# A change to a kernel

A Trainium2 kernel in raw Bass. Each change is traced through the code before it is run; then its result is given, and at the end why.

## The inputs

From the reference program:

~~~python
D_MODEL = 1024
BATCH = 1
SEQ = 1024
DEPTH = 2
DEC_BATCH = 8
DEC_SEQ = 8
PAST_LEN = 8192
PAGE_SIZE = 128
HEAD_DIM = 64
A_WIDTH = D_MODEL // 4
B_WIDTH = D_MODEL // 2
C_WIDTH = D_MODEL - A_WIDTH - B_WIDTH
A_HEADS = A_WIDTH // HEAD_DIM
B_HEADS = B_WIDTH // HEAD_DIM
B_KV_HEADS = B_HEADS // 2
C_HEADS = C_WIDTH // HEAD_DIM
MIX_WIDTH = A_WIDTH + B_WIDTH + C_WIDTH
IDX_HEADS = 8
IDX_DIM = 64
TOPK_MAX = 256
Q_BLOCK = 128
ROT_DIM = HEAD_DIM // 4
ROPE_THETA = 500000.0
MLSTM_CHUNK = 64
DECAY_LORA = 64
AAA_LORA = 64
GATE_LORA = 128
RWKV_LN_EPS = 64e-5
NORM_EPS = 1e-6
D_FF = ((8 * D_MODEL + 767) // 768) * 256
A_SPLITS = (A_WIDTH, A_WIDTH, A_WIDTH, A_WIDTH, 2 * A_HEADS)
B_SPLITS = (B_WIDTH, B_KV_HEADS * HEAD_DIM, B_KV_HEADS * HEAD_DIM,
            IDX_HEADS * IDX_DIM, IDX_DIM, IDX_HEADS)
C_SPLITS = (C_WIDTH, C_WIDTH, C_WIDTH, DECAY_LORA, AAA_LORA, GATE_LORA)
A_PROJ = sum(A_SPLITS)
B_PROJ = sum(B_SPLITS)
C_PROJ = sum(C_SPLITS)
~~~

The reference program's inputs, by name, type and shape:

~~~text
x_prompt: float32 [1, 1024, 1024]
x_sample: float32 [8, 8, 1024]
cache_k: float32 [2, 640, 128, 4, 64]
cache_v: float32 [2, 640, 128, 4, 64]
cache_idx_k: float32 [2, 640, 128, 64]
state_mlstm_C: float32 [2, 8, 4, 64, 64]
state_mlstm_n: float32 [2, 8, 4, 64]
state_mlstm_m: float32 [2, 8, 4]
state_rwkv_shift: float32 [2, 8, 1024]
state_rwkv_S: float32 [2, 8, 4, 64, 64]
page_table: int32 [8, 64]
norm_mix: float32 [2, 1024]
w_in: float32 [2, 1024, 3664]
mlstm_gate_b: float32 [2, 8]
mlstm_norm: float32 [2, 256]
rwkv_mu: float32 [2, 1024]
rwkv_w0: float32 [2, 256]
rwkv_w2: float32 [2, 64, 256]
rwkv_a0: float32 [2, 256]
rwkv_a2: float32 [2, 64, 256]
rwkv_g2: float32 [2, 128, 256]
rwkv_k_k: float32 [2, 256]
rwkv_k_a: float32 [2, 256]
rwkv_r_k: float32 [2, 4, 64]
rwkv_ln_w: float32 [2, 256]
rwkv_ln_b: float32 [2, 256]
w_out: float32 [2, 1024, 1024]
norm_ffn: float32 [2, 1024]
w_gate: float32 [2, 1024, 2816]
w_up: float32 [2, 1024, 2816]
w_down: float32 [2, 2816, 1024]
norm_final: float32 [1024]
~~~

## The kernel

This version passes the check below. Parts that the changes do not touch are left out, as marked.

~~~python
from contextlib import ExitStack
import math
import numpy as np
import concourse.bass as bass
from concourse import mybir
F32 = mybir.dt.float32
U32 = mybir.dt.uint32
I32 = mybir.dt.int32
BF16 = mybir.dt.bfloat16
ALU = mybir.AluOpType
ACT = mybir.ActivationFunctionType
AX = mybir.AxisListType.X
P = 128
# ... lines 14 to 21 left out
TILES = NT + 1
ROWS = TILES * P
HD = 64
# ... lines 25 to 29 left out
CH = 4
CW = 256
# ... lines 32 to 65 left out
    def sem(self, name):
        s = self.nc.alloc_semaphore(name=f"{name}_{self.nc.next_id()}")
        self.sems.append(s)
        return s
# ... lines 70 to 79 left out
    def __init__(self, eng, sem, base=0):
        self.eng, self.sem, self.base, self.n = eng, sem, base, 0
# ... lines 82 to 106 left out
def stage_front(nc, l, io, sc, const):
# ... lines 108 to 145 left out
    with Stage(nc) as st:
# ... lines 147 to 152 left out
        cs = st.sb("cs", [P, TILES, 2, 8])
# ... lines 154 to 179 left out
        one = st.sb("one", [P, 1])
# ... lines 181 to 190 left out
        ident, masks = const["ident"], const["masks"]
        pair, below = masks[:, HALVES, :], masks[:, SECOND_HALF, :]
        (g_loaded, ws_loaded, angles, sumsq, root, normed, xT_psum, nT_ready, chunk_done, chunk_out, rotated, turned, turned_out, chain_s, fixed) = (st.sem(n) for n in (
# ... lines 194 to 204 left out
        with nc.Block() as block:
            @block.sync
            def _(sp):
# ... lines 208 to 290 left out
                sp.dma_start(cs[:, :, :, :].rearrange("p t a b -> p t (a b)"), io["rope"].rearrange("(t p) n -> p t n", p=P)).then_inc(angles, 16)
# ... lines 292 to 501 left out
            def _(dve):
                chain = Chain(dve, chain_s)
# ... lines 504 to 511 left out
                def rotate(u):
# ... lines 513 to 517 left out
                    cos = cs[:, t, 0:1, :].to_broadcast([P, nh, 8])
                    sin = cs[:, t, 1:2, :].to_broadcast([P, nh, 8])
# ... lines 520 to 555 left out
                def lay_queries():
# ... lines 557 to 559 left out
                    for f in range(2):
# ... lines 561 to 564 left out
                        ins = dve.tensor_tensor(dst, masks[r, PICK:PICK + 1, f * DT:(f + 1) * DT].to_broadcast([HD, GROUP, DT]),
# ... lines 566 to 586 left out
                def select(k):
                    if k == 0:
                        dve.wait_ge(placed, PIECES + 1)
                        dve.memset(s[NS:P, HALF:], STRUCK_OUT)
                        chain(dve.tensor_tensor(s[0:NS, HALF:], s[0:NS, HALF:], masks[0:NS, CAUSAL_QK8, 0:NS], ALU.add))
# ... lines 592 to 656 left out
def stage_mlstm(nc, l, io, sc, const):
    H1 = HD + 1
    CHAINED = 21
    def group(seqs, W, tiles, row0, tag):
        G, L = seqs, W // seqs
        with Stage(nc) as st:
# ... lines 663 to 755 left out
            def body(i):
                S_ = st.sem
# ... lines 758 to 761 left out
                kw_r, st_p, chain_s, ms_r, rt_r, og_e, y_r = S_("kw_ready"), S_("state_psum"), S_("dve_chain"), S_("ms"), S_("root"), S_("og_exp"), S_("y_ready")
# ... lines 763 to 772 left out
                with nc.Block() as block:
                    @block.sync
                    def _(sp):
# ... lines 776 to 779 left out
                        for t in range(T):
                            sp.wait_ge(y_r, t + 2)
# ... lines 782 to 787 left out
                    def _(pe):
                        def tile(t, b_):
                            at, a = counts(t), a_s[b_]
                            pe.wait_ge(y_r, t + 1)
# ... lines 792 to 805 left out
                            mask = const["masks"][0:W, CAUSAL_ST if G == 1 else CAUSAL_ST8, 0:W]
# ... lines 807 to 846 left out
                    def _(act):
                        def tile(t, b_):
                            at, a = counts(t), a_s[b_]
                            act.wait_ge(y_r, t + 1)
# ... lines 851 to 868 left out
                    def _(dve):
                        def tile(t, b_):
                            at, a = counts(t), a_s[b_]
                            chain = Chain(dve, chain_s, CHAINED * t)
# ... lines 873 to 876 left out
                            if G > 1:
# ... lines 878 to 883 left out
                                for hh in range(AH):
                                    dve.tensor_tensor(vm[0:W, hh, :, :], v1[0:W, hh, :].unsqueeze(1).to_broadcast([W, G, H1]),
                                                      const["masks"][0:W, SEQ_OF, 0:G].unsqueeze(2).to_broadcast([W, G, H1]), ALU.mult)
# ... lines 887 to 955 left out
                            dve.tensor_tensor(yo[b_][0:W, :], og[0:W, 1, :], h[0:W, :, :].rearrange("p h d -> p (h d)"), ALU.mult).then_inc(y_r, 1)
                            assert T == 1 or chain.n == CHAINED
                        dve.memset(yo[0][:, :], 0.0).then_inc(y_r, 1)
# ... lines 959 to 997 left out
def stage_rwkv(nc, l, io, sc, const):
    CHAINED = 30
    def group(seqs, W, tiles, row0, tag):
        G = seqs
        C = CHUNK if G == 1 else DT
        NC = W // C
        NG = 1 if G == 1 else G
        levels = int(math.log2(C))
        m_strict, m_incl = (STRICT64, INCL64) if G == 1 else (STRICT8, INCL8)
        with Stage(nc) as st:
# ... lines 1008 to 1012 left out
            ST = st.sb("ST", [HD, CH, NG, HD])
            nat = st.sb("S_natural", [HD, NG, CH, HD])
# ... lines 1015 to 1026 left out
            dc = st.sb("chunk_decay", [HD, CH, NC])
# ... lines 1028 to 1032 left out
            til = st.sb("tilde", [P, 4, CW])
# ... lines 1034 to 1043 left out
            sa = st.sb("sa", [P, CH, HD])
# ... lines 1045 to 1051 left out
            masks = const["masks"]
            def hw(t, W_=W):
                return t[0:W_, 0:CH * W].rearrange("p (h t) -> p h t", h=CH)
            def hv(t, n=W):
                return t[0:n, 0:CH * HD].rearrange("p (h v) -> p h v", h=CH)
            def mask4(k):
                return masks[0:W, k:k + 1, 0:W].to_broadcast([W, CH, W])
# ... lines 1059 to 1062 left out
            with nc.Block() as block:
# ... lines 1064 to 1080 left out
                def _(dve):
                    dve.memset(wa2[:, :], 0.0).then_inc(zeroed, 1)
                    if G == 1:
                        dve.memset(ST[:, :, :, :], 0.0).then_inc(copied, 1)
                    else:
                        dve.memset(gm[:, :, :, :, :], 0.0).then_inc(copied, 1)
                        for bb in range(G):
                            dve.wait_ge(turned, bb + 1)
                            dve.tensor_copy(ST[:, :, bb, :], hv(bk[bb % 2], HD)).then_inc(copied, 1)
# ... lines 1090 to 1101 left out
            def body(i):
                S_ = st.sem
# ... lines 1104 to 1106 left out
                Mn_r, Y_p, Y_r, X_p, X_r = (S_(n) for n in ("level_mask", "Y_psum", "Y_ready", "X_psum", "X_ready"))
                U_p, U_r, W_p, W_r, sa_p, sa_r, S_p, S_r, y_p = (S_(n) for n in ("U_psum", "U_ready", "W_psum", "W_ready", "sa_psum", "sa_ready", "S_psum", "S_ready", "y_psum"))
                var_r, std_r, y_r, chain_s, msk_r = (S_(n) for n in ("var", "std", "y_ready", "dve_chain", "masked"))
                x_loaded, stored = ([st.sem(f"{n}{b}") for b in range(2)] for n in ("x_loaded", "stored"))
                added = ((lora_o, 2), (til_r, 4), (tT_p, 4), (tT_r, 4), (prod, 5), (prod_r, 5), (Mn_r, levels - 1), (Y_p, levels - 1), (Y_r, levels - 1),
                         (X_p, 2 * levels - 3), (X_r, 2 * levels - 1), (W_p, 2), (W_r, 2), (sa_p, NC), (sa_r, NC), (S_p, NC), (S_r, NC))
# ... lines 1113 to 1119 left out
                with nc.Block() as block:
                    @block.sync
                    def _(sp):
# ... lines 1123 to 1127 left out
                        for t in range(T):
                            sp.wait_ge(y_r, t + 2)
# ... lines 1130 to 1134 left out
                    def _(act):
                        def tile(t, b):
                            at, x = counts(t), xs[b]
                            act.wait_ge(y_r, t + 1)
# ... lines 1139 to 1155 left out
                            act.activation(dc[:, :, :], bk[4][0:HD, 0:CH * NC].rearrange("p (h c) -> p h c", h=CH), ACT.Exp).then_inc(dc_r, 1)
# ... lines 1157 to 1159 left out
                            act.wait_ge(var_r, at(var_r, 1))
                            act.activation(sm[0:W, 5, :], sm[0:W, 4, :], ACT.Sqrt, bias=const["lneps"][0:W, 0:1], scale=1.0 / HD).then_inc(std_r, 1)
                        each_tile(act, tile)
                    @block.tensor
                    def _(pe):
                        def tile(t, b):
                            at, x = counts(t), xs[b]
                            pe.wait_ge(y_r, t + 1)
# ... lines 1168 to 1175 left out
                            pe.matmul(bk[3][0:W, 0:CW], masks[0:W, m_incl, 0:W], ld[0:W, :], start=True, stop=True).then_inc(cum_p, 1)
                            which = masks[0:W, CHUNK_OF if G == 1 else SEQ_OF, 0:NC]
                            for hh in range(CH):
                                ins = pe.matmul(bk[4][0:HD, hh * NC:(hh + 1) * NC], ld[0:W, hh * HD:(hh + 1) * HD], which, start=True, stop=True)
                            ins.then_inc(dc_p, 1)
                            for n, b_ in enumerate((5, 6, 7, 0)):
                                pe.wait_ge(til_r, at(til_r, n + 1))
                                for hh in range(CH):
                                    ins = pe.transpose(bk[b_][0:HD, hh * W:(hh + 1) * W], til[0:W, n, hh * HD:(hh + 1) * HD], ident[0:W, 0:W])
# ... lines 1185 to 1191 left out
                            for j in range(1, levels):
                                pe.wait_ge(X_r, at(X_r, 2 * j))
                                pe.wait_ge(Mn_r, at(Mn_r, j))
                                for hh in range(CH):
                                    ins = pe.matmul(bk[7][0:W, hh * W:(hh + 1) * W], Mn[0:W, hh, :], X[0:W, hh, :], start=True, stop=True)
                                ins.then_inc(Y_p, 1)
                                pe.wait_ge(Y_r, at(Y_r, j))
                                if j == 1:
                                    pe.wait_ge(dc_r, at(dc_r, 1))
                                if j < levels - 1:
                                    for hh in range(CH):
                                        ins = pe.matmul(bk[0][0:W, hh * W:(hh + 1) * W], XT[0:W, hh, :], Y[0:W, hh, :], start=True, stop=True)
                                    ins.then_inc(X_p, 1)
                                for hh in range(CH):
                                    ins = pe.matmul(bk[4][0:W, hh * W:(hh + 1) * W], Y[0:W, hh, :], XT[0:W, hh, :], start=True, stop=True)
                                ins.then_inc(X_p, 1)
# ... lines 1208 to 1211 left out
                            ins.then_inc(U_p, 1)
                            pe.wait_ge(X_r, at(X_r, 2 * levels - 1))
                            for hh in range(CH):
                                ins = pe.matmul(bk[3][0:HD, hh * W:(hh + 1) * W], til[0:W, 0, hh * HD:(hh + 1) * HD], XT[0:W, hh, :], start=True, stop=True)
                            ins.then_inc(W_p, 1)
                            pe.wait_ge(U_r, at(U_r, 1))
                            for hh in range(CH):
                                ins = pe.matmul(bk[2][0:W, hh * HD:(hh + 1) * HD], XT[0:W, hh, :], U[0:W, hh, :], start=True, stop=True)
                            ins.then_inc(W_p, 1)
                            pe.wait_ge(W_r, at(W_r, 2))
                            if G == 1:
                                for c in range(NC):
                                    cs = slice(c * C, (c + 1) * C)
                                    if c:
                                        pe.wait_ge(S_r, at(S_r, c))
                                    for hh in range(CH):
                                        ins = pe.matmul(bk[5][cs, hh * HD:(hh + 1) * HD], GT[:, hh, cs], ST[:, hh, 0, :], start=True, stop=True)
                                    ins.then_inc(sa_p, 1)
                                    for hh in range(CH):
                                        pe.matmul(bk[6][cs, hh * HD:(hh + 1) * HD], tT[:, 3, hh, cs], ST[:, hh, 0, :], start=True, stop=True)
                                    pe.wait_ge(sa_r, at(sa_r, c + 1))
                                    for hh in range(CH):
                                        pe.matmul(bk[7][0:HD, hh * HD:(hh + 1) * HD], til[cs, 1, hh * HD:(hh + 1) * HD], sa[cs, hh, :], start=True, stop=False)
                                        ins = pe.matmul(bk[7][0:HD, hh * HD:(hh + 1) * HD], til[cs, 2, hh * HD:(hh + 1) * HD],
                                                        x[cs, 2 * CW + hh * HD:2 * CW + (hh + 1) * HD], start=False, stop=True)
                                    ins.then_inc(S_p, 1)
                            else:
                                pe.wait_ge(msk_r, at(msk_r, 1))
                                for hh in range(CH):
                                    for bb in range(NG):
                                        ins = pe.matmul(bk[5][0:W, hh * HD:(hh + 1) * HD], gm[:, 0, hh, bb, :], ST[:, hh, bb, :], start=(bb == 0), stop=(bb == NG - 1))
                                ins.then_inc(sa_p, 1)
                                for hh in range(CH):
                                    for bb in range(NG):
                                        pe.matmul(bk[6][0:W, hh * HD:(hh + 1) * HD], gm[:, 1, hh, bb, :], ST[:, hh, bb, :], start=(bb == 0), stop=(bb == NG - 1))
                                pe.wait_ge(sa_r, at(sa_r, 1))
                                pe.wait_ge(msk_r, at(msk_r, 2))
                                for hh in range(CH):
                                    for k in range(2):
                                        ins = pe.matmul(bk[(7, 4, 1, 2)[hh]][0:HD, :], til[0:W, 1 + k, hh * HD:(hh + 1) * HD],
                                                        sm_v[0:W, k, hh, :, :].rearrange("p g v -> p (g v)"), start=(k == 0), stop=(k == 1))
                                ins.then_inc(S_p, 1)
                            for hh in range(CH):
                                pe.matmul(bk[0][0:W, hh * HD:(hh + 1) * HD], MT[0:W, 1, hh, :], sa[0:W, hh, :], start=True, stop=False)
                                ins = pe.matmul(bk[0][0:W, hh * HD:(hh + 1) * HD], MT[0:W, 2, hh, :], V(hh), start=False, stop=True)
                            ins.then_inc(y_p, 1)
                        each_tile(pe, tile)
                    @block.vector
                    def _(dve):
                        def tile(t, b):
                            at, x = counts(t), xs[b]
                            chain = Chain(dve, chain_s, CHAINED * t)
# ... lines 1264 to 1292 left out
                            dve.scalar_tensor_tensor(out=til[R_, 0, :], in0=kk[R_, :], scalar=-1.0, in1=ex[R_, 2, :], op0=ALU.mult, op1=ALU.mult).then_inc(til_r, 1)
                            dve.tensor_tensor(til[R_, 1, :], zz[R_, 0:CW], ex[R_, 1, :], ALU.mult).then_inc(til_r, 1)
                            dve.tensor_tensor(til[R_, 2, :], ck[R_, :], ex[R_, 1, :], ALU.mult).then_inc(til_r, 1)
                            dve.tensor_tensor(til[R_, 3, :], x[R_, 0:CW], ex[R_, 0, :], ALU.mult).then_inc(til_r, 1)
                            dve.wait_ge(prod, at(prod, 1))
                            chain(dve.tensor_copy(LT[R_, :, :], hw(bk[1])))
                            dve.tensor_tensor(Mn[R_, :, :], LT[R_, :, :], mask4(LEVEL_ST + 1), ALU.mult).then_inc(Mn_r, 1)
                            chain(dve.tensor_tensor(XT[R_, :, :], LT[R_, :, :], mask4(LEVEL_ST), ALU.mult))
                            idb = ident[0:W, 0:W].unsqueeze(1).to_broadcast([W, CH, W])
                            dve.tensor_tensor(XT[R_, :, :], XT[R_, :, :], idb, ALU.add).then_inc(X_r, 1)
                            dve.wait_ge(prod, at(prod, 2))
                            chain(dve.tensor_tensor(X[R_, :, :], hw(bk[2]), mask4(LEVEL_TS), ALU.mult))
                            dve.tensor_tensor(X[R_, :, :], X[R_, :, :], idb, ALU.add).then_inc(X_r, 1)
                            for j in range(1, levels):
# ... lines 1307 to 1311 left out
                                dve.wait_ge(Y_p, at(Y_p, j))
                                dve.tensor_copy(Y[R_, :, :], hw(bk[7])).then_inc(Y_r, 1)
                                if j < levels - 1:
                                    dve.tensor_tensor(Mn[R_, :, :], LT[R_, :, :], mask4(LEVEL_ST + j + 1), ALU.mult).then_inc(Mn_r, 1)
                                    dve.wait_ge(X_p, at(X_p, 2 * j))
                                    dve.tensor_tensor(X[R_, :, :], hw(bk[0]), X[R_, :, :], ALU.add).then_inc(X_r, 1)
                                else:
                                    dve.wait_ge(X_p, at(X_p, 2 * j - 1))
                                dve.tensor_tensor(XT[R_, :, :], hw(bk[4]), XT[R_, :, :], ALU.add).then_inc(X_r, 1)
                            dve.wait_ge(U_p, at(U_p, 1))
                            dve.tensor_copy(U[R_, :, :], hv(bk[1])).then_inc(U_r, 1)
                            dve.wait_ge(W_p, at(W_p, 1))
                            dve.tensor_copy(GT[:, :, :], hw(bk[3], HD)).then_inc(W_r, 1)
                            dve.wait_ge(W_p, at(W_p, 2))
                            dve.tensor_copy(Wv[R_, :, :], hv(bk[2])).then_inc(W_r, 1)
                            dve.wait_ge(W_r, at(W_r, 2))
                            if G == 1:
                                for c in range(NC):
                                    cs = slice(c * C, (c + 1) * C)
                                    dve.wait_ge(sa_p, at(sa_p, c + 1))
                                    dve.tensor_tensor(sa[cs, :, :], bk[5][cs, 0:CW].rearrange("p (h v) -> p h v", h=CH), Wv[cs, :, :], ALU.add).then_inc(sa_r, 1)
                                    dve.wait_ge(S_p, at(S_p, c + 1))
                                    chain(dve.tensor_tensor(ST[:, :, 0, :], hv(bk[7], HD), ST[:, :, 0, :], ALU.add))
                                    dve.tensor_tensor(ST[:, :, 0, :], ST[:, :, 0, :], dc[:, :, c:c + 1].to_broadcast([HD, CH, HD]), ALU.mult).then_inc(S_r, 1)
                            else:
# ... lines 1337 to 1341 left out
                                seqm = masks[0:W, SEQ_OF, 0:NG].unsqueeze(2).to_broadcast([W, NG, HD])
                                dve.wait_ge(sa_p, at(sa_p, 1))
                                dve.tensor_tensor(sa[R_, :, :], hv(bk[5]), Wv[R_, :, :], ALU.add).then_inc(sa_r, 1)
                                dve.wait_ge(sa_r, at(sa_r, 1))
                                for hh in range(CH):
                                    dve.tensor_tensor(sm_v[R_, 0, hh, :, :], sa[R_, hh, :].unsqueeze(1).to_broadcast([W, NG, HD]), seqm, ALU.mult)
                                    ins = dve.tensor_tensor(sm_v[R_, 1, hh, :, :], x[R_, 2 * CW + hh * HD:2 * CW + (hh + 1) * HD].unsqueeze(1).to_broadcast([W, NG, HD]), seqm, ALU.mult)
                                ins.then_inc(msk_r, 1)
                                dve.wait_ge(S_p, at(S_p, 1))
                                for hh in range(CH):
                                    chain(dve.tensor_tensor(ST[:, hh, :, :], bk[(7, 4, 1, 2)[hh]][0:HD, :].rearrange("p (g v) -> p g v", v=HD), ST[:, hh, :, :], ALU.add))
                                    dve.tensor_tensor(ST[:, hh, :, :], ST[:, hh, :, :], dc[:, hh, :].unsqueeze(2).to_broadcast([HD, NG, HD]), ALU.mult)
                            dve.wait_ge(y_p, at(y_p, 1))
                            chain(dve.tensor_copy(y[R_, :, :], hv(bk[6])))
                            chain(dve.tensor_tensor(y[R_, :, :], hv(bk[0]), y[R_, :, :], ALU.add))
# ... lines 1357 to 1361 left out
                            dve.tensor_reduce(sm[R_, 4, :], yq[R_, :, :], AX, ALU.add).then_inc(var_r, 1)
                            dve.wait_ge(std_r, at(std_r, 1))
# ... lines 1364 to 1370 left out
                            dve.tensor_tensor(yo[b][R_, :, :], y[R_, :, :], h4(gg[R_, :]), ALU.mult).then_inc(y_r, 1)
                            assert T == 1 or chain.n == CHAINED
                        dve.memset(yo[0][:, :, :], 0.0).then_inc(y_r, 1)
# ... lines 1374 to 1382 left out
            stored = st.sem("stored")
            with nc.Block() as block:
                @block.tensor
                def _(pe):
                    for bb in range(NG):
                        if bb >= 2:
                            pe.wait_ge(copied, bb - 1)
                        for k in range(CH):
                            ins = pe.transpose(bk[bb % 2][0:HD, k * HD:(k + 1) * HD], ST[:, k, bb, :], ident[0:HD, 0:HD])
                        ins.then_inc(turned, 1)
                @block.vector
                def _(dve):
                    for bb in range(NG):
                        dve.wait_ge(turned, bb + 1)
                        dve.tensor_copy(nat[:, bb, :, :], hv(bk[bb % 2], HD)).then_inc(copied, 1)
                @block.sync
                def _(sp):
                    sp.wait_ge(copied, NG)
                    for bb in range(NG):
                        sp.dma_start(layer(io[tag + "_rwkv_S"], l)[bb].rearrange("h v k -> v h k"), nat[:, bb]).then_inc(stored, 16)
                    sp.wait_ge(stored, 16 * NG)
    group(DB, NS, 1, SEQ, "s")
def interleave(*costs):
    done = [0.0] * len(costs)
    at = [0] * len(costs)
    total = [sum(c) for c in costs]
    order = []
    while any(n < len(c) for n, c in zip(at, costs)):
        w = min((w for w in range(len(costs)) if at[w] < len(costs[w])), key=lambda w: done[w] / total[w])
        done[w] += costs[w][at[w]]
        at[w] += 1
        order.append(w)
    return order
def walk(order, *strands):
    for w in order:
        next(strands[w])
    for s in strands:
        assert next(s, None) is None
# ... lines 1421 to 1427 stand in the diff
    wa2 = st.sb("wa2", [P, 2 * CW])
    g2 = st.sb("g2", [P, CW])
    ST = st.sb("ST", [HD, CH, HD])
    xs = [st.sb(f"pc_tile{b}", [P, C_PROJ]) for b in range(2)]
    pvs = [st.sb(f"prev_tile{b}", [P, C_PROJ]) for b in range(2)]
    yo = [st.sb(f"y_out{b}", [P, CH, HD]) for b in range(2)]
    dl = st.sb("delta", [P, C_PROJ])
    nat = dl[0:HD, 0:CH * HD].rearrange("p (h v) -> p h v", h=CH)
    lg = st.sb("lora_in", [P, 2, P])
    lT = st.sb("lora_T", [P, 2, W])
    sg = st.sb("sig", [P, 2, CW])
    zz = st.sb("z", [P, 2 * CW])
    ld = st.sb("log_decay", [P, CW])
    gg = st.sb("g_gate", [P, CW])
    ex = st.sb("expo", [P, 3, CW])
    ce = st.sb("cum_excl", [P, CW])
    dc = st.sb("chunk_decay", [HD, CH, NC])
    kk = st.sb("kk", [P, CW])
    tt = st.sb("tmp", [P, CW])
    ck = st.sb("k_new", [P, CW])
    sm = st.sb("small", [P, 10, CH])
    bon = st.sb("bonus", [P, CH])
    til = st.sb("tilde", [P, 4, CW])
    tT = st.sb("tilde_T", [HD, 4, CH, W])
    LT = st.sb("LT", [P, CH, W])
    MT = st.sb("M_T", [P, 3, CH, W])
    X = st.sb("X", [P, CH, W])
    XT = st.sb("XT", [P, CH, W])
    Y = st.sb("Yl", [P, CH, W])
    Mn = st.sb("Mn", [P, CH, W])
    U = st.sb("U", [P, CH, HD])
    Wv = st.sb("Wv", [P, CH, HD])
    GT = st.sb("GT", [HD, CH, W])
    sa = st.sb("sa", [P, CH, HD])
    y = st.sb("y", [P, CH, HD])
    yq = tt[:, :].rearrange("p (h v) -> p h v", h=CH)
    ident, masks = const["ident"], const["masks"]
    (loaded, zeroed, shifted, lora_in, lora_p, lora_T, lora_o, g_out, z_r, sig_r, ld_r, cum_p, ce_r, exp_r, dc_p, dc_r, ss_r, nrm_r, til_r, tT_p, tT_r, prod, prod_r) = (st.sem(n) for n in (
        "rw_loaded", "rw_zeroed", "shifted", "lora_in", "lora_T_psum", "lora_T", "lora_out", "g_out", "z_ready", "sig_ready", "ld_ready", "cum_psum", "cum_excl", "exp_ready", "dc_psum", "dc_ready",
        "ss", "norm", "tilde", "tilde_T_psum", "tilde_T", "product", "product_out"))
    (Mn_r, Y_p, Y_r, X_p, X_r, U_p, U_r, W_p, W_r, sa_p, sa_r, S_p, S_r, y_p, y0_r, var_r, std_r, y_r, chain_s, S_turned, S_nat, S_stored) = (st.sem(n) for n in (
        "level_mask", "Y_psum", "Y_ready", "X_psum", "X_ready", "U_psum", "U_ready", "W_psum", "W_ready", "sa_psum", "sa_ready", "S_psum", "S_ready", "y_psum", "y_copied", "var", "std", "rw_y_ready", "rw_dve_chain",
        "S_turned", "S_natural", "S_stored"))
    x_loaded, stored = ([st.sem(f"rw_{n}{b}") for b in range(2)] for n in ("x_loaded", "stored"))
# ... lines 1472 to 1479 stand in the diff
        return at
    def hw(t, n=P):
        return t[0:n, 0:CH * W].rearrange("p (h t) -> p h t", h=CH)
    def hv(t, n=P):
        return t[0:n, 0:CH * HD].rearrange("p (h v) -> p h v", h=CH)
    def mask4(k):
        return masks[:, k:k + 1, :].to_broadcast([P, CH, W])
    def sync(sp):
        def load(t):
            b = t % 2
            sp.dma_start(xs[b][:, :], sc["pc"][t * P:(t + 1) * P, :]).then_inc(x_loaded[b], 16)
            sp.dma_start(pvs[b][:, :], sc["prev"][t * P:(t + 1) * P, :]).then_inc(x_loaded[b], 16)
        one = lambda n: layer(io[n], l)[0, :] if len(io[n].shape) == 2 else layer(io[n], l).rearrange("a b -> (a b)")
        load(0)
        for dst, src in ((vec["mu"][:, :], "rwkv_mu"), (vec["wa0"][:, 0:CW], "rwkv_w0"), (vec["wa0"][:, CW:2 * CW], "rwkv_a0"),
                         (vec["k_k"][:, :], "rwkv_k_k"), (vec["k_a"][:, :], "rwkv_k_a"), (vec["r_k"][:, :], "rwkv_r_k"),
                         (vec["ln_w"][:, :], "rwkv_ln_w"), (vec["ln_b"][:, :], "rwkv_ln_b")):
            sp.dma_start(dst, all_rows(one(src))).then_inc(loaded, 16)
        sp.dma_start(g2[:, :], layer(io["rwkv_g2"], l)).then_inc(loaded, 16)
        sp.wait_ge(zeroed, 1)
        sp.dma_start(wa2[0:HD, 0:CW], layer(io["rwkv_w2"], l)).then_inc(loaded, 16)
        sp.dma_start(wa2[HD:P, CW:2 * CW], layer(io["rwkv_a2"], l)).then_inc(loaded, 16)
        load(1)
        for t in range(NT):
            for k in range(STEPS):
                if k == 2 and t:
                    sp.wait_ge(y_r, t)
                    sp.dma_start(sc["y"][(t - 1) * P:t * P, AW + BW:D], yo[(t - 1) % 2][:, :, :].rearrange("p h d -> p (h d)")).then_inc(stored[(t - 1) % 2], 16)
                    if t + 1 < NT:
                        load(t + 1)
                yield
        sp.wait_ge(y_r, NT)
        sp.dma_start(sc["y"][(NT - 1) * P:NT * P, AW + BW:D], yo[(NT - 1) % 2][:, :, :].rearrange("p h d -> p (h d)")).then_inc(stored[(NT - 1) % 2], 16)
        sp.wait_ge(S_nat, 1)
        sp.dma_start(layer(io["p_rwkv_S"], l)[0].rearrange("h v k -> v h k"), nat[:, :, :]).then_inc(S_stored, 16)
        sp.wait_ge(S_stored, 16)
        for b in range(2):
            sp.wait_ge(stored[b], 8 * NT)
        yield
    def scalar(act):
        for t in range(NT):
            at, x = counts(t), xs[t % 2]
            act.wait_ge(y_r, t)
# ... lines 1523 to 1543 left out
            act.activation(dc[:, :, :], bk[0][0:HD, 0:CH * NC].rearrange("p (h c) -> p h c", h=CH), ACT.Exp).then_inc(dc_r, 1)
# ... lines 1545 to 1552 left out
            for j in range(1, levels):
                act.wait_ge(Y_p, at(Y_p, j))
                act.activation(Y[:, :, :], hw(bk[2]), ACT.Copy).then_inc(Y_r, 1)
                yield
                yield
            act.wait_ge(U_p, at(U_p, 1))
            act.activation(U[:, :, :], hv(bk[1]), ACT.Copy).then_inc(U_r, 1)
            act.wait_ge(W_p, at(W_p, 1))
            act.activation(GT[:, :, :], hw(bk[3], HD), ACT.Copy).then_inc(W_r, 1)
            yield
            act.wait_ge(W_p, at(W_p, 2))
            act.activation(Wv[:, :, :], hv(bk[2]), ACT.Copy).then_inc(W_r, 1)
            yield
            for k in range(2 * NC):
                yield
            act.wait_ge(S_p, at(S_p, NC))
            act.activation(y[:, :, :], hv(bk[0]), ACT.Copy).then_inc(y0_r, 1)
            yield
            yield
            act.wait_ge(var_r, at(var_r, 1))
            act.activation(sm[:, 5, :], sm[:, 4, :], ACT.Sqrt, bias=const["lneps"][:, 0:1], scale=1.0 / HD).then_inc(std_r, 1)
# ... lines 1574 to 1576 left out
    def tensor(pe):
# ... lines 1578 to 1581 left out
        for t in range(NT):
# ... lines 1583 to 1586 left out
            pe.wait_ge(y_r, t)
# ... lines 1588 to 1600 left out
            pe.matmul(bk[3][:, 0:CW], masks[:, INCL64, :], ld[:, :], start=True, stop=True).then_inc(cum_p, 1)
            each(lambda hh: bk[0][0:HD, hh * NC:(hh + 1) * NC], lambda hh: ld[:, hh * HD:(hh + 1) * HD], lambda hh: masks[:, CHUNK_OF, 0:NC]).then_inc(dc_p, 1)
            yield
            yield
            for n, b_ in enumerate((1, 2, 3, 0)):
# ... lines 1606 to 1609 left out
                    pe.wait_ge(dc_r, at(dc_r, 1))
                for hh in range(CH):
                    ins = pe.transpose(bk[b_][0:HD, hh * W:(hh + 1) * W], til[:, n, hh * HD:(hh + 1) * HD], ident[:, :])
                ins.then_inc(tT_p, 1)
                if n % 2:
                    yield
            pe.wait_ge(tT_r, at(tT_r, 4))
            for n, (b_, a_, c_) in enumerate(((1, 1, 0), (2, 0, 1), (3, 2, 0), (0, 1, 3), (1, 2, 3))):
                if n == 4:
                    pe.wait_ge(Mn_r, at(Mn_r, 1))
                each(cols(b_), lambda hh: tT[:, a_, hh, :], lambda hh: tT[:, c_, hh, :]).then_inc(prod, 1)
                if n in (1, 3, 4):
                    yield
            for j in range(1, levels):
                pe.wait_ge(X_r, at(X_r, 2 * j))
                pe.wait_ge(Mn_r, at(Mn_r, j))
                each(cols(2), lambda hh: Mn[:, hh, :], lambda hh: X[:, hh, :]).then_inc(Y_p, 1)
                yield
                pe.wait_ge(Y_r, at(Y_r, j))
                if j == 1:
                    pe.wait_ge(prod_r, at(prod_r, 2))
                if j < levels - 1:
                    each(cols(3), lambda hh: XT[:, hh, :], lambda hh: Y[:, hh, :]).then_inc(X_p, 1)
                each(cols(0), lambda hh: Y[:, hh, :], lambda hh: XT[:, hh, :]).then_inc(X_p, 1)
                yield
            pe.wait_ge(prod_r, at(prod_r, 3))
            each(vals(1), lambda hh: MT[:, 0, hh, :], V).then_inc(U_p, 1)
            pe.wait_ge(X_r, at(X_r, 2 * levels - 1))
            each(cols(3, HD), lambda hh: til[:, 0, hh * HD:(hh + 1) * HD], lambda hh: XT[:, hh, :]).then_inc(W_p, 1)
            yield
            pe.wait_ge(U_r, at(U_r, 1))
            each(vals(2), lambda hh: XT[:, hh, :], lambda hh: U[:, hh, :]).then_inc(W_p, 1)
            yield
            pe.wait_ge(W_r, at(W_r, 2))
            for c in range(NC):
                cs = slice(c * C, (c + 1) * C)
                if c or t:
                    pe.wait_ge(S_r, at(S_r, c))
# ... lines 1648 to 1659 stand in the diff
                pe.matmul(bk[2][:, hh * HD:(hh + 1) * HD], MT[:, 1, hh, :], sa[:, hh, :], start=True, stop=False)
                ins = pe.matmul(bk[2][:, hh * HD:(hh + 1) * HD], MT[:, 2, hh, :], V(hh), start=False, stop=True)
            ins.then_inc(y_p, 1)
            yield
            yield
            yield
            yield
        pe.wait_ge(S_r, NC * NT)
        pe.wait_ge(y_r, NT)
        for k in range(CH):
            ins = pe.transpose(bk[0][0:HD, k * HD:(k + 1) * HD], ST[:, k, :], ident[0:HD, 0:HD])
        ins.then_inc(S_turned, 1)
        yield
    def vector(dve):
        h4 = lambda t: t.rearrange("p (h d) -> p h d", d=HD)
        bc = lambda t: t.unsqueeze(2).to_broadcast([P, CH, HD])
        idb = ident[:, :].unsqueeze(1).to_broadcast([P, CH, W])
        dve.memset(wa2[:, :], 0.0).then_inc(zeroed, 1)
        dve.memset(ST[:, :, :], 0.0).then_inc(zeroed, 1)
        dve.wait_ge(zeroed, 2)
        dve.wait_ge(loaded, 16 * N_LOADED)
        for t in range(NT):
            at, b, x = counts(t), t % 2, xs[t % 2]
            chain = Chain(dve, chain_s, CHAINED * t)
            dve.wait_ge(x_loaded[b], 32 * (t // 2 + 1))
            chain(dve.tensor_tensor(dl[:, :], pvs[b][:, :], x[:, :], ALU.subtract))
            chain(dve.tensor_tensor(dl[:, :], dl[:, :], vec["mu"][:, :], ALU.mult))
            dve.tensor_tensor(x[:, :], x[:, :], dl[:, :], ALU.add).then_inc(shifted, 1)
            yield
            dve.wait_ge(shifted, at(shifted, 1))
            chain(dve.tensor_tensor(kk[:, :], x[:, CW:2 * CW], vec["k_k"][:, :], ALU.mult))
            chain(dve.tensor_tensor(tt[:, :], kk[:, :], kk[:, :], ALU.mult))
            dve.tensor_reduce(sm[:, 0, :], h4(tt[:, :]), AX, ALU.add).then_inc(ss_r, 1)
            yield
            dve.wait_ge(lora_o, at(lora_o, 1))
            dve.tensor_tensor(zz[:, :], bk[1][:, :], vec["wa0"][:, :], ALU.add).then_inc(z_r, 1)
            yield
            dve.wait_ge(sig_r, at(sig_r, 1))
# ... lines 1698 to 1711 left out
            dve.scalar_tensor_tensor(out=til[:, 0, :], in0=kk[:, :], scalar=-1.0, in1=ex[:, 2, :], op0=ALU.mult, op1=ALU.mult).then_inc(til_r, 1)
            dve.tensor_tensor(til[:, 1, :], zz[:, 0:CW], ex[:, 1, :], ALU.mult).then_inc(til_r, 1)
            yield
            dve.tensor_tensor(til[:, 2, :], ck[:, :], ex[:, 1, :], ALU.mult).then_inc(til_r, 1)
            dve.tensor_tensor(til[:, 3, :], x[:, 0:CW], ex[:, 0, :], ALU.mult).then_inc(til_r, 1)
            yield
            dve.wait_ge(prod, at(prod, 1))
            chain(dve.tensor_copy(LT[:, :, :], hw(bk[1])))
            dve.tensor_tensor(Mn[:, :, :], LT[:, :, :], mask4(LEVEL_ST + 1), ALU.mult).then_inc(Mn_r, 1)
            chain(dve.tensor_tensor(XT[:, :, :], LT[:, :, :], mask4(LEVEL_ST), ALU.mult))
            dve.tensor_tensor(XT[:, :, :], XT[:, :, :], idb, ALU.add).then_inc(X_r, 1)
            yield
            dve.wait_ge(prod, at(prod, 2))
            chain(dve.tensor_tensor(X[:, :, :], hw(bk[2]), mask4(LEVEL_TS), ALU.mult))
            dve.tensor_tensor(X[:, :, :], X[:, :, :], idb, ALU.add).then_inc(X_r, 1)
            yield
            for n, (b_, mk) in enumerate(((3, STRICT64), (0, INCL64))):
                dve.wait_ge(prod, at(prod, 3 + n))
                dve.tensor_tensor(MT[:, n, :, :], hw(bk[b_]), mask4(mk), ALU.mult).then_inc(prod_r, 1)
            yield
            for j in range(1, levels):
                if j == 1:
                    dve.wait_ge(prod, at(prod, 5))
                    dve.tensor_tensor(MT[:, 2, :, :], hw(bk[1]), mask4(INCL64), ALU.mult).then_inc(prod_r, 1)
                dve.wait_ge(Y_p, at(Y_p, j))
                if j < levels - 1:
                    dve.tensor_tensor(Mn[:, :, :], LT[:, :, :], mask4(LEVEL_ST + j + 1), ALU.mult).then_inc(Mn_r, 1)
                yield
                if j < levels - 1:
                    dve.wait_ge(X_p, at(X_p, 2 * j - 1))
                    dve.tensor_tensor(X[:, :, :], hw(bk[3]), X[:, :, :], ALU.add).then_inc(X_r, 1)
                    dve.wait_ge(X_p, at(X_p, 2 * j))
                else:
                    dve.wait_ge(X_p, at(X_p, 2 * j - 1))
                dve.tensor_tensor(XT[:, :, :], hw(bk[0]), XT[:, :, :], ALU.add).then_inc(X_r, 1)
                yield
            yield
            chain(dve.tensor_tensor(tt[:, :], x[:, 0:CW], ck[:, :], ALU.mult))
            chain(dve.tensor_tensor(tt[:, :], tt[:, :], vec["r_k"][:, :], ALU.mult))
            chain(dve.tensor_reduce(bon[:, :], h4(tt[:, :]), AX, ALU.add))
            yield
            dve.wait_ge(W_r, at(W_r, 2))
            for c in range(NC):
                cs = slice(c * C, (c + 1) * C)
                dve.wait_ge(sa_p, at(sa_p, c + 1))
# ... lines 1757 to 1764 stand in the diff
            dve.wait_ge(y0_r, at(y0_r, 1))
            chain(dve.tensor_tensor(y[:, :, :], hv(bk[2]), y[:, :, :], ALU.add))
            yield
            chain(dve.tensor_reduce(sm[:, 6, :], y[:, :, :], AX, ALU.add))
            chain(dve.tensor_scalar(sm[:, 7, :], sm[:, 6, :], -1.0 / HD, None, ALU.mult))
            chain(dve.tensor_tensor(y[:, :, :], y[:, :, :], bc(sm[:, 7, :]), ALU.add))
            yield
            chain(dve.tensor_tensor(dl[:, 0:CW].rearrange("p (h d) -> p h d", d=HD), y[:, :, :], y[:, :, :], ALU.mult))
            dve.tensor_reduce(sm[:, 4, :], h4(dl[:, 0:CW]), AX, ALU.add).then_inc(var_r, 1)
            yield
            dve.wait_ge(std_r, at(std_r, 1))
            chain(dve.reciprocal(sm[:, 8, :], sm[:, 5, :]))
            chain(dve.tensor_tensor(y[:, :, :], y[:, :, :], bc(sm[:, 8, :]), ALU.mult))
            chain(dve.tensor_tensor(y[:, :, :], y[:, :, :], h4(vec["ln_w"][:, :]), ALU.mult))
            chain(dve.tensor_tensor(y[:, :, :], y[:, :, :], h4(vec["ln_b"][:, :]), ALU.add))
            chain(dve.tensor_tensor(y[:, :, :], y[:, :, :], yq[:, :, :], ALU.add))
            dve.wait_ge(g_out, at(g_out, 1))
            if t >= 2:
                dve.wait_ge(stored[b], 16 * (t // 2))
            dve.tensor_tensor(yo[b][:, :, :], y[:, :, :], h4(gg[:, :]), ALU.mult).then_inc(y_r, 1)
            assert chain.n == CHAINED, chain.n
            yield
        dve.wait_ge(S_turned, 1)
        dve.tensor_copy(nat[:, :, :], hv(bk[0], HD)).then_inc(S_nat, 1)
        yield
    tile = [4.0, 2.0, 2.0, 2.0, 3.0, 2.0, 2.0, 3.5, 2.5, 2.5] + [2.5, 3.0] * (levels - 1) + [2.5, 2.5] + [2.0, 2.5] * NC + [2.5, 2.0, 2.0, 3.0]
    assert len(tile) == STEPS
    return tile * NT + [2.0], sync, scalar, tensor, vector
def dsa_strand(nc, st, l, io, sc, const, bk):
    FIRST = TOPK // P
    TOPPED = list(range(FIRST, NT))
    NTOP = len(TOPPED)
    BITS = 31
    width = lambda i: (i + 1) * P
    off = {i: sum(width(j) for j in TOPPED if j < i) for i in TOPPED}
    ALL = sum(width(i) for i in TOPPED)
    STRUCK = -3e38
    NDVE = NTOP // 2
# ... lines 1803 to 1824 left out
    one = st.sb("one", [P, 1])
    bit = st.sb("bit", [P, BITS], I32)
    bit_f = st.sb("bit_value", [P, BITS])
    sums = st.sb("sign_sums", [P, NACT])
# ... lines 1829 to 1837 left out
    ident, masks = const["ident"], const["masks"]
    po, pt = bk[3], bk[2]
    loaded, k_loaded, idx_p, idx_r, idx_used, s_p, s_r, mx_r, x_r, p_r, pt_p, pt_r, o_p, o_r, cand_r, signed, chain_s = (st.sem(n) for n in (
# ... lines 1841 to 1988 left out
    def vector(dve):
        chain = Chain(dve, chain_s)
        part = lambda t, i: t[:, off[i]:off[i] + width(i)]
        def weigh(n):
# ... lines 1993 to 2001 left out
            if h == IH - 1:
                last = acc[:, off[i] + i * P:off[i] + width(i)]
                chain(dve.tensor_tensor(last, last, masks[:, CAUSAL_QK, :], ALU.add))
# ... lines 2005 to 2086 left out
        for n in range(len(IDX)):
            weigh(n)
            if n == len(IDX) - 1:
                dve.memset(early[:, 0:P], 0.0)
                chain(dve.tensor_copy(early[:, P:2 * P], masks[:, CAUSAL_QK, :]))
# ... lines 2092 to 2147 left out
        bk = [st.ps(f"bank{n}", [P, 512]) for n in range(8)]
# ... lines 2149 to 2168 left out
def attend_strand(nc, st, l, io, sc, const, bk):
# ... lines 2170 to 2219 left out
    ident, masks = const["ident"], const["masks"]
    (loaded, t_loaded, zeroed, turned_c, parted, pick_r, found_p, found_u, k_ready, bias_p, biased, q_r, kt_p, kt_r, qk, mx_r, e_r, pT_p, pd_r, v_used, o_p, y_r, chain_s) = (st.sem(n) for n in (
# ... lines 2222 to 2234 left out
    def sync(sp):
# ... lines 2236 to 2251 left out
        for j in range(JOBS):
            if j - 1 in out_at:
                u = out_at[j - 1]
                sp.wait_ge(y_r, u + 1)
# ... lines 2256 to 2271 left out
    def tensor(pe):
# ... lines 2273 to 2289 left out
        def begin(g):
# ... lines 2291 to 2293 left out
            pe.matmul(pb, masks[0:NS, ROWS_OF + g, :], const["new_bias"][:, :], start=True, stop=True).then_inc(bias_p, 1)
# ... lines 2295 to 2313 left out
        def value(m):
            u, i = m // BATCHES, m % PER
            out = bk[4][0:R, 0:KW]
            if m % BATCHES == 0:
                pe.wait_ge(pd_r, u + 1)
                if u:
                    pe.wait_ge(y_r, u)
# ... lines 2321 to 2366 left out
    def vector(dve):
        chain = Chain(dve, chain_s)
# ... lines 2369 to 2434 left out
        def finish(u):
# ... lines 2436 to 2438 left out
            chain(dve.tensor_tensor(om[:, :, :], pO, masks[:, KV_OF, 0:KVH].unsqueeze(2).to_broadcast([R, KVH, HD]), ALU.mult))
# ... lines 2440 to 2442 left out
            dve.tensor_scalar(o[b][:, :], osum[:, :], mx[b][:, 3:4], None, ALU.mult).then_inc(y_r, 1)
# ... lines 2444 to 2472 left out
def mlstm_strand(nc, st, l, io, sc, const, bk):
# ... lines 2474 to 2476 left out
    CHAINED = 18
# ... lines 2478 to 2521 left out
    ident, masks, ones = const["ident"], const["masks"], const["ones"]
    (loaded, made, gates, gates_T, absd, exped, logged, rows_s, rows_e, dd, cols_p, dec_p, cols_r, dec_r, k_p, q_p, k_r, q_r, og_e, ub_r) = (st.sem(n) for n in (
        "ml_loaded", "ml_made", "gates", "gates_T", "absd", "exped", "logged", "rows", "rows_exp", "dec_diag", "cols_psum", "dec_psum", "cols_ready", "dec_ready", "k_psum", "q_psum", "k_ready", "q_ready", "og_exp", "u_blocks_ready"))
    (v_r, u_p, E_r, s_p, s_r, kw_r, it_p, t1_r, in_p, nd_r, st_p, c_r, ms_r, rt_r, y_r, chain_s, turned, natural, st_stored) = (st.sem(n) for n in (
        "v_ready", "u_psum", "decay_ready", "ms_psum", "ms_ready", "kw_ready", "inter", "inter_ready", "intra", "nd_ready", "state_psum", "state_ready", "ms", "root", "ml_y_ready", "ml_dve_chain", "ml_turned", "ml_natural", "ml_state_stored"))
    a_loaded, stored = ([st.sem(f"ml_{n}{b_}") for b_ in range(2)] for n in ("a_loaded", "stored"))
    def sync(sp):
# ... lines 2529 to 2534 left out
        for t in range(NT):
            for k in range(STEPS):
                if k == 1 and t:
                    sp.wait_ge(y_r, t)
# ... lines 2539 to 2542 left out
        sp.wait_ge(y_r, NT)
# ... lines 2544 to 2553 left out
    def tensor(pe):
        for t in range(NT):
# ... lines 2556 to 2595 left out
            pe.matmul(pU, ident[:, :], masks[:, CAUSAL_ST:CAUSAL_ST + 1, :].to_broadcast([P, AH, W]), start=False, stop=True).then_inc(u_p, 1)
# ... lines 2597 to 2626 left out
    def scalar(act):
        for t in range(NT):
# ... lines 2629 to 2632 left out
            act.wait_ge(y_r, t)
# ... lines 2634 to 2661 left out
    def vector(dve):
# ... lines 2663 to 2667 left out
        for t in range(NT):
            b_, a = t % 2, a_s[t % 2]
            chain = Chain(dve, chain_s, CHAINED * t)
# ... lines 2671 to 2747 left out
            dve.tensor_tensor(yo[b_][:, :], og[:, 1, :], h[:, :, :].rearrange("p h d -> p (h d)"), ALU.mult).then_inc(y_r, 1)
            dve.wait_ge(c_r, t + 1)
            assert chain.n == CHAINED, chain.n
# ... lines 2751 to 2760 left out
        bk = [st.ps(f"bank{n}", [P, 512]) for n in range(8)]
# ... lines 2762 to 2780 left out
def stage_mix_out(nc, l, io, sc, const, nT):
    def turned_here(t):
        return range(KT) if t == NT else (0, 1, 6, 7)
    with Stage(nc) as st:
# ... lines 2785 to 2795 left out
        w_loaded, g_loaded, yT_psum, yT_ready, mixed, x_new, sumsq, root, chain_s, normed, nT_psum, nT_ready, stored = (st.sem(n) for n in (
            "w_loaded", "g_loaded", "yT_psum", "yT_ready", "mixed", "x_new", "sumsq", "root", "dve_chain", "normed", "nT_psum", "nT_ready", "stored"))
        y_loaded, x_loaded = ([st.sem(f"{n}{t}") for t in range(TILES)] for n in ("y_loaded", "x_loaded"))
        with nc.Block() as block:
# ... lines 2800 to 2886 left out
            def _(dve):
                chain = Chain(dve, chain_s)
# ... lines 2889 to 2927 left out
def ffn_up(nc, l, io, sc, const, nT, w_down, wd_loaded):
# ... lines 2929 to 2939 left out
    with Stage(nc) as st:
# ... lines 2941 to 2958 left out
        t_r, s_r, product, p1_r, read, exped, weighed, h_r, chain_s = (st.sem(n) for n in (
# ... lines 2960 to 2971 left out
        with nc.Block() as block:
# ... lines 2973 to 3041 left out
            def _(dve):
                chain = Chain(dve, chain_s)
# ... lines 3044 to 3204 left out
def stage_final(nc, io, sc, const):
    with Stage(nc) as st:
# ... lines 3207 to 3210 left out
        g_loaded, sumsq, root, chain_s, normed, stored = (st.sem(n) for n in ("g_loaded", "sumsq", "root", "dve_chain", "normed", "stored"))
        x_loaded = [st.sem(f"x_loaded{t}") for t in range(TILES)]
        with nc.Block() as block:
# ... lines 3214 to 3231 left out
            def _(dve):
                chain = Chain(dve, chain_s)
# ... lines 3234 to 3249 left out
def stage_start(nc, io, sc, const):
    with Stage(nc) as st:
        filled = st.sem("filled")
        laid = st.sem("laid")
        with nc.Block() as block:
# ... lines 3255 to 3261 left out
            def _(sp):
# ... lines 3263 to 3265 left out
                sp.dma_start(const["masks"][:, :, :], io["masks"].rearrange("m p n -> p m n")).then_inc(laid, 16)
# ... lines 3267 to 3270 left out
def build(nc, io):
# ... lines 3272 to 3284 left out
    with ExitStack() as ctx:
        const = {}
        for name, shape in (("ident", [P, P]), ("eps", [P, 1]), ("ones", [P, P]), ("lneps", [P, 1]),
                            ("masks", [P, NMASK, P])):
# ... lines 3289 to 3315 left out
        same = (s // c == t // c)
# ... lines 3317 to 3337 left out
CAUSAL_ST, CAUSAL_ST8, STRICT64, INCL64, LOWER64, STRICT8, INCL8, LOWER8, CAUSAL_QK, CAUSAL_QK8 = range(10)
# ... lines 3339 to 3353 left out
def kernel(**inputs):
# ... lines 3355 to 3369 left out
    host["masks"] = mask_tables()
# ... lines 3371 to 3380 left out
~~~

## The check

Each version is built for the chip and then run in the instruction-level simulator with its race detector on. The run must end, and the outputs must be finite and agree with the reference within bounds. A version can fail by a data race, a semaphore race, a deadlock, NaN or inf, wrong values, a read of memory that it has not written, or a refusal by the build. The simulator fills memory that was never written with NaN and refuses most reads of bytes that still belong to an earlier tile. The race detector takes semaphore waits and drains, with what follows from them, as order. Queue order serves between TensorE's matmuls and transposes, except in the row-tile case below; on another engine it does not order a compute instruction's write after an earlier compute instruction's read, whatever the distance. It also counts as data races, when nothing orders them, two engines on one PSUM bank and 32-partition quadrant, reads included; two matmuls from different row tiles of one tiling mode into one bank and quadrant; and two Pool instructions in which different Q7 cores both read or both write the same 16 partitions, the cores being counted from each operand's start partition. A wait on an engine's compute instruction covers its earlier compute instructions. Most reads of SBUF or PSUM bytes last written under another tensor's name are refused, padding included.

## Change 1, to the kernel above

~~~diff
--- before.py
+++ after.py
@@ -1421,7 +1421,7 @@
 def rwkv_strand(nc, st, l, io, sc, const, bk):
     W, C, NC, levels = P, CHUNK, P // CHUNK, 6
     STEPS = 10 + 2 * (levels - 1) + 2 + 2 * NC + 1 + 3
-    CHAINED = 29
+    CHAINED = 27
     vec = {}
     for name, n in (("mu", C_PROJ), ("wa0", 2 * CW), ("k_k", CW), ("k_a", CW), ("r_k", CW), ("ln_w", CW), ("ln_b", CW)):
         vec[name] = st.sb("v_" + name, [P, n])
@@ -1472,8 +1472,6 @@
     N_LOADED = 11
     added = ((lora_o, 2), (til_r, 4), (tT_p, 4), (tT_r, 4), (prod, 5), (prod_r, 3), (Mn_r, levels - 1), (Y_p, levels - 1), (Y_r, levels - 1),
              (X_p, 2 * levels - 3), (X_r, 2 * levels - 1), (W_p, 2), (W_r, 2), (sa_p, NC), (sa_r, NC), (S_p, NC), (S_r, NC))
-    keep_awake = ident[:, 0:P // 2].bitcast(BF16)
-    awake_row = masks[:, CAUSAL_ST:CAUSAL_ST + 2, :].rearrange("p a n -> p (a n)").bitcast(BF16)
     def counts(t):
         def at(sem, n):
             return next((m for s_, m in added if s_ is sem), 1) * t + n
@@ -1648,12 +1646,12 @@
                 each(lambda hh: bk[1][cs, hh * HD:(hh + 1) * HD], lambda hh: GT[:, hh, cs], lambda hh: ST[:, hh, :]).then_inc(sa_p, 1)
                 each(lambda hh: bk[0][cs, hh * HD:(hh + 1) * HD], lambda hh: tT[:, 3, hh, cs], lambda hh: ST[:, hh, :])
                 yield
-                for n in range(2):
-                    pe.matmul(bk[3][:, :], keep_awake, awake_row, start=True, stop=True)
+                pe.matmul(bk[3][0:HD, 0:CW], ident[0:HD, 0:HD], ST[:, :, :].rearrange("p h v -> p (h v)"), start=True, stop=False)
+                for hh in range(CH):
+                    pe.matmul(bk[3][0:HD, hh * HD:(hh + 1) * HD], til[cs, 2, hh * HD:(hh + 1) * HD], x[cs, 2 * CW + hh * HD:2 * CW + (hh + 1) * HD], start=False, stop=False)
                 pe.wait_ge(sa_r, at(sa_r, c + 1))
                 for hh in range(CH):
-                    pe.matmul(bk[3][0:HD, hh * HD:(hh + 1) * HD], til[cs, 1, hh * HD:(hh + 1) * HD], sa[cs, hh, :], start=True, stop=False)
-                    ins = pe.matmul(bk[3][0:HD, hh * HD:(hh + 1) * HD], til[cs, 2, hh * HD:(hh + 1) * HD], x[cs, 2 * CW + hh * HD:2 * CW + (hh + 1) * HD], start=False, stop=True)
+                    ins = pe.matmul(bk[3][0:HD, hh * HD:(hh + 1) * HD], til[cs, 1, hh * HD:(hh + 1) * HD], sa[cs, hh, :], start=False, stop=(hh == CH - 1))
                 ins.then_inc(S_p, 1)
                 yield
             for hh in range(CH):
@@ -1757,8 +1755,7 @@
                 dve.tensor_tensor(sa[cs, :, :], bk[1][cs, 0:CW].rearrange("p (h v) -> p h v", h=CH), Wv[cs, :, :], ALU.add).then_inc(sa_r, 1)
                 yield
                 dve.wait_ge(S_p, at(S_p, c + 1))
-                chain(dve.tensor_tensor(ST[:, :, :], hv(bk[3], HD), ST[:, :, :], ALU.add))
-                dve.tensor_tensor(ST[:, :, :], ST[:, :, :], dc[:, :, c:c + 1].to_broadcast([HD, CH, HD]), ALU.mult).then_inc(S_r, 1)
+                dve.tensor_tensor(ST[:, :, :], hv(bk[3], HD), dc[:, :, c:c + 1].to_broadcast([HD, CH, HD]), ALU.mult).then_inc(S_r, 1)
                 yield
             chain(dve.tensor_tensor(yq[:, :, :], h4(x[:, 2 * CW:3 * CW]), bc(bon[:, :]), ALU.mult))
             dve.wait_ge(y_p, at(y_p, 1))
~~~

### Trace

1. The diff, hunk by hunk.
 - `CHAINED = 29` becomes 27 in `rwkv_strand`; this is the base step of `chain_s` per tile.
 - `keep_awake` and `awake_row` are removed; both are views of `ident` and `masks`.
 - PE, per chunk c: the two dummy matmuls into `bk[3][:, :]` go. A matmul of `ident[0:HD, 0:HD]` with `ST` into `bk[3][0:HD, 0:CW]` (start=True) comes in, then four `til[.., 2, ..]` by V matmuls before `wait_ge(sa_r)`, then four `til[.., 1, ..]` by `sa` after it, all start=False.
 - DVE, per chunk: the chained add of `bk[3]` to `ST` goes; one multiply of `bk[3]` by `dc` writes `ST` and increments `S_r`.

2. Chain count. Per tile the add ran once per chunk, NC = P // CHUNK. With C printed as the 64-row chunk (STRICT64, INCL64) NC = 2, so 29 − 2 = 27. The `assert chain.n == CHAINED` holds if the old one did. `Chain(dve, chain_s, CHAINED * t)` starts tile t at 27t, matching 27 increments per tile. No other printed user of this strand's `chain_s` appears. This closes.

3. Removed names. Are `keep_awake` or `awake_row` used elsewhere in the strand? Printed lines show only the removed loop; lines 1578 to 1581 and 1588 to 1600 are left out, and the strand's early warm-up could sit there. The printed uses end with the hunk, so nothing printed breaks.

4. Operand legality of the new first matmul. Stationary `ident[0:64, 0:64]`: K = 64, M = 64. Moving `ST[:, :, :].rearrange("p h v -> p (h v)")`: `ST` is [HD, CH, HD] = [64, 4, 64], contiguous, 256 columns. Output 64 partitions by 256 fp32 = 1024 bytes, inside one 2 KiB bank. Both operands start at partition 0 and are F32. Legal. Result is identity.T @ ST = ST, columns hh*64 + v, as `hv(bk[3], HD)` reads.

5. Accumulate bits. The first matmul clears the bits of bank 3 over quadrants 0 and 1, then sets columns 0 to 255. The following start=False matmuls write columns hh*64 to hh*64+63 in the same 64 partitions; bits are set, so they add. Each column gets ST + til2ᵀV + til1ᵀsa. Formerly each head had its own start=True, which cleared the whole bank's bits, but each head's pair ended before the next began. Now there is only one start, so no group clears another's bits. `stop` is True only at hh == 3; the Trainium skill says the last flag has no observable effect on hardware. Could the simulator refuse a read of heads 0 to 2 without stop? The DVE reads after the final matmul. The skill says the chip allows a synchronised read of a partial sum in the middle of a group; on the chip that is not an error.

6. Row tiles. For c = 0, `cs` = 0:64: operands at partitions 0 to 63, same row tile as `ident[0:HD]` and `ST`. For c = 1, `cs` = 64:128: `til[64:128, 2, ..]` and `x[64:128, ..]` have K = 64 starting at partition 64, hence row position 64. The new first matmul has K = 64 starting at 0, hence row position 0. Both write bank 3, partitions 0 to 63, with M = 64, so one tiling mode (64 rows by 64 columns). What orders the `ident` matmul before the first `til[cs, 2]` matmul? Between them is only the Python `for hh in range(CH)`; no wait, no semaphore. The preceding `yield` merely hands the tracing on. Queue order serves for TensorE pairs except across row tiles, and the skill's PSUM page says that two TensorE writes from different row tiles of one mode into one bank and quadrant collide.

7. Is there a similar pair in the old code, so the suspicion needs testing? Formerly in c = 1, the writes to bank 3 were the dummy matmuls (K = 128, full rows, a different mode) followed by K = 64 at row 64. Before that, c = 0's matmuls at row 0 wrote bank 3, but c = 1 begins with `wait_ge(S_r, at(S_r, 1))`, and `S_r` follows `S_p`, so they were complete. In banks 1 and 0, `GT[:, hh, cs]` and `tT[:, 3, hh, cs]` have K = 64 at row 0 and outputs at `cs`, all one row tile. So the old code had no unordered pair across rows 0 and 64 in one bank and quadrant; the changed code has one in each tile at c = 1.

8. Could the later `wait_ge(sa_r)` order the pair? It stands after the `til2` matmuls, so it comes too late. It depends on `sa_p`, incremented on the bank 1 matmul before the new code, so it says nothing about the `ident` matmul. Hence `ident` at row 0 and `til[64:128, 2, 0:64]` at row 64 stand unordered on bank 3, quadrants 0 and 1. In c = 0 all are row 0 and queue order suffices.

9. Bank 3's other users. `W_p`'s first group wrote `cols(3, HD)`, read by ACT into `GT` with `W_r`; PE waits `W_r` 2 before the loop, so the new early write follows that read. For c = 1, the DVE read of bank 3 in c = 0 increments `S_r`, and PE waits for `S_r` before bank 1's matmuls in c = 1. For tile t, c = 0 waits `S_r` at `at(S_r, 0)` = 2t. No new engine conflict there.

10. `ST` and data flow. PE's `ST` reads in c precede `S_p`; a wait on an engine's compute instruction covers its earlier compute instructions, so the DVE overwrite after `wait_ge(S_p)` is ordered. For t = 0, c = 0, `ST` comes from the memset with `zeroed` 2; the skipped `S_r` wait was already skipped for the GT matmuls, and DVE later work feeding `til_r` orders it. The DVE multiply has one PSUM input and `dc` in SBUF, legal, and `dc` is written by ACT before `dc_r`; the old multiply read the same operand at the same place, with DVE transitively behind PE's `dc_r` wait at `til`. Algebra: (ST + sum) times dc, unchanged.

11. Weighing. Values, counts, bits and operand shapes stand. The one fault is at c = 1 of every tile: row tile 0 then row tile 64 into bank 3, partitions 0 to 63, with no semaphore between. It is present on every schedule, since the two stand adjacent on the queue. The forecast is a race report on that bank conflict.

Verdict before the run: it fails with a data race (chance of passing: 7 in 100).

### Result

The version failed with a data race.

~~~text
PsumBankConflict: PSUM bank conflict (core 0): PE WRITE(bank3_9322) and the earlier PE WRITE(bank3_9322) both use PSUM bank 3, partitions 0-31, and nothing orders them: the earlier instruction is PE instruction #2568 and engine PE is only synchronized with PE instructions through #2555. PSUM collision: two Tensor Engine matmuls from different row tiles (stationary operands at SBUF partitions 0 and 64, tiling mode 64x64) write the same PSUM bank quadrant (partitions 0-63 and 0-63) without ordering. The PE array runs different row tiles of one tiling mode concurrently; on trn2 this is NRT error 1004 (PSUM_COLLISION) at 4 or more fp32 columns per matmul and silently wrong sums at 1-2 columns.
Prior Instruction I-10925 :  PE Matmult out=[dt.float32@bank3_9322_set:[[512, 64], [1, 256]]] in=[dt.float32@ST_9336_set:[[256, 64], [1, 256]], dt.float32@c_ident_set:[[128, 64], [1, 64]]] start_tensor_calc=True stop_tensor_calc=False tile_size=(64, 64) tile_position=(0, 0) 
Current Instruction I-10926 :  PE Matmult out=[dt.float32@bank3_9322_set:[[512, 64], [1, 64]]] in=[dt.float32@pc_tile0_9337_set+66048:[[1024, 64], [1, 64]], dt.float32@tilde_9358_set+66048:[[1024, 64], [1, 64]]] start_tensor_calc=False stop_tensor_calc=False tile_size=(64, 64) tile_position=(64, 0) 
~~~

## Trying a fix

Steps 6 to 8 found this fault. The prior write is `ident` with `ST` at tile_position (0, 0), the current one `til[cs, 2, ..]` at (64, 0), both 64x64 on bank 3. PE is synchronized only through #2555, short of #2568.

~~~diff
--- before.py
+++ after.py
@@ -1644,8 +1644,9 @@
                 if c or t:
                     pe.wait_ge(S_r, at(S_r, c))
+                pe.matmul(bk[3][0:HD, 0:CW], ident[0:HD, 0:HD], ST[:, :, :].rearrange("p h v -> p (h v)"), start=True, stop=False)
                 each(lambda hh: bk[1][cs, hh * HD:(hh + 1) * HD], lambda hh: GT[:, hh, cs], lambda hh: ST[:, hh, :]).then_inc(sa_p, 1)
                 each(lambda hh: bk[0][cs, hh * HD:(hh + 1) * HD], lambda hh: tT[:, 3, hh, cs], lambda hh: ST[:, hh, :])
                 yield
-                pe.matmul(bk[3][0:HD, 0:CW], ident[0:HD, 0:HD], ST[:, :, :].rearrange("p h v -> p (h v)"), start=True, stop=False)
+                pe.wait_ge(sa_p, at(sa_p, c + 1))
                 for hh in range(CH):
                     pe.matmul(bk[3][0:HD, hh * HD:(hh + 1) * HD], til[cs, 2, hh * HD:(hh + 1) * HD], x[cs, 2 * CW + hh * HD:2 * CW + (hh + 1) * HD], start=False, stop=False)
~~~

With the `ident` matmul ahead of the bank 1 group, PE's wait for `sa_p` covers it before any `til[cs, 2, ..]` write, still ahead of the `sa_r` wait. `at(sa_p, c + 1)` is the count DVE already uses, and no increment is added. Bank 3 is free there, since the `W_r` and `S_r` waits come first. What remains is a fault hidden by the first, such as the open `stop` flags of heads 0 to 2, which looks unlikely. Chance of passing: 88 in 100.

The patched version passed the check.

The pass confirms that PE's own wait on `sa_p` orders the `ident` matmul before the `til[cs, 2, ..]` writes, and that the simulator accepts the open `stop` flags; the patched version was not run on a chip. It cures the fault. PE now waits for the bank 1 group before the `til[cs, 2, ..]` writes, and does so at c = 0 too, where queue order sufficed. No other printed place needs mending.

## Why change 1 failed

The rule is in the check and in the Trainium skill's PSUM page: different row tiles of one tiling mode may not write one bank and quadrant unordered. Before the change, PE's wait for `S_r` stood between the row-0 writes of c = 0 and the row-64 writes of c = 1, and the dummy matmuls had K = 128, another mode. On a chip the skill gives error 1004 at 4 or more columns, and here there are 256 and 64 (not run).

The trace in hindsight. Steps 6 and 8 decide the case and hold. Recounted: 29 − 2 = 27 chained increments; `S_r` at c = 0 of tile t is 2t; 4 × 64 = 256 columns, 1024 bytes. Step 2 took the chunk of 64 from mask names, its definition being left out; the offset 66048 = 64 × 1024 + 512 confirms row 64. Step 3 left the removed names open, since lines of the strand are left out; the program was built, so nothing needed them. Step 5's doubt about `stop` on only the last head is settled for the simulator by the patched version, which keeps those flags; this settles nothing about the chip.

To carry over. Where two matmuls write one PSUM bank and quadrant, in one accumulation group or not, compare the start partitions of their stationary operands, for every chunk where they are sliced by chunk; if the two are different row tiles of one tiling mode, look for a wait before the later one that covers the completion of the earlier one.
